# A change to a kernel

A Trainium2 kernel in Tile for eight cores. Each change is traced through the code before it is run; then its result is given, and at the end why.

## The inputs

From the reference program:

~~~python
D_MODEL = 1024
BATCH = 1
SEQ = 512
DEPTH = 2
N_EVEN = (DEPTH + 1) // 2
N_ODD = DEPTH // 2
ATTN_HEADS = 4
QK_DIM = 64
V_DIM = 2 * QK_DIM
ATTN_WIDTH = ATTN_HEADS * V_DIM
Q_BLOCK = 128
LRU_WIDTH = D_MODEL // 2
LRU_HEADS = 4
LRU_HEAD_DIM = LRU_WIDTH // LRU_HEADS
CONV_WIDTH = 4
LRU_C = 8.0
LRU_MIN_RAD = 0.9
LRU_MAX_RAD = 0.999
Q_COLS = ATTN_HEADS * 2 * QK_DIM
K_COLS = ATTN_HEADS * 2 * QK_DIM
V_COLS = ATTN_WIDTH
IN_COLS = Q_COLS + K_COLS + V_COLS + 2 * LRU_WIDTH
MIX_WIDTH = ATTN_WIDTH + LRU_WIDTH
FOURIER_GROUPS = 4
FOURIER_GROUP_DIM = D_MODEL // FOURIER_GROUPS
D_FF = -(-8 * D_MODEL // (3 * 256)) * 256
EPS = 1e-6
kernel_name = 'hybrid_diffattn_rglru_fnet_encoder'
_drawn_inputs = setup_float32
def setup_float32(seed: int = 0) -> dict:
    key = jax.random.key(0)
    ks = jax.random.split(key, 24)
    f32 = jnp.float32
    D = D_MODEL
    nrm = lambda k, shape, s: jax.random.normal(k, shape, f32) * s
    gain = lambda k, shape: 1.0 + 0.05 * jax.random.normal(k, shape, f32)
    rad2 = jax.random.uniform(ks[20], (N_EVEN, 2, LRU_WIDTH), f32,
                              LRU_MIN_RAD ** 2, LRU_MAX_RAD ** 2)
    a0 = jnp.sqrt(rad2)
    return {
        'x': jax.random.normal(ks[0], (BATCH, SEQ, D), f32),
        'ln_mix_pre': gain(ks[1], (DEPTH, D)),
        'ln_mix_post': gain(ks[2], (DEPTH, D)),
        'ln_ffn_pre': gain(ks[3], (DEPTH, D)),
        'ln_ffn_post': gain(ks[4], (DEPTH, D)),
        'w_in': nrm(ks[5], (N_EVEN, D, IN_COLS), D ** -0.5),
        'w_mix_out': nrm(ks[6], (N_EVEN, MIX_WIDTH, D), MIX_WIDTH ** -0.5),
        'lambda_q1': nrm(ks[7], (N_EVEN, QK_DIM), 0.1),
        'lambda_k1': nrm(ks[8], (N_EVEN, QK_DIM), 0.1),
        'lambda_q2': nrm(ks[9], (N_EVEN, QK_DIM), 0.1),
        'lambda_k2': nrm(ks[10], (N_EVEN, QK_DIM), 0.1),
        'attn_subln': gain(ks[11], (N_EVEN, V_DIM)),
        'conv_w': nrm(ks[12], (N_EVEN, CONV_WIDTH, LRU_WIDTH), CONV_WIDTH ** -0.5),
        'conv_b': nrm(ks[13], (N_EVEN, LRU_WIDTH), 0.01),
        'lru_w_a': nrm(ks[14], (N_EVEN, 2, LRU_HEADS, LRU_HEAD_DIM, LRU_HEAD_DIM), LRU_HEAD_DIM ** -0.5),
        'lru_b_a': nrm(ks[15], (N_EVEN, 2, LRU_WIDTH), 0.01),
        'lru_w_i': nrm(ks[16], (N_EVEN, 2, LRU_HEADS, LRU_HEAD_DIM, LRU_HEAD_DIM), LRU_HEAD_DIM ** -0.5),
        'lru_b_i': nrm(ks[17], (N_EVEN, 2, LRU_WIDTH), 0.01),
        'lru_lambda': jnp.log(a0) - jnp.log1p(-a0),
        'w_fourier_out': nrm(ks[18], (N_ODD, D, D), D ** -0.5),
        'w_ffn_gate': nrm(ks[19], (DEPTH, D, D_FF), D ** -0.5),
        'w_ffn_up': nrm(ks[21], (DEPTH, D, D_FF), D ** -0.5),
        'w_ffn_down': nrm(ks[22], (DEPTH, D_FF, D), D_FF ** -0.5),
    }
def setup_float32(seed=0):
    import zlib
    import numpy as np
    out = dict(_drawn_inputs(seed))
    spreads = {}
    factors = {'lambda_q2': 5.371,
     'lambda_k2': 26.618,
     'lru_b_a': 51.938,
     'lru_b_i': 31.575,
     'lambda_q1': 64.0,
     'lambda_k1': 64.0}
    for name, (base, spread) in spreads.items():
        noise = np.random.default_rng([zlib.crc32(name.encode()), seed]).standard_normal(out[name].shape)
        drawn = base * np.exp(spread * noise) if base else spread * noise
        out[name] = __import__('jax').numpy.asarray(drawn.astype(out[name].dtype))
    for name, factor in factors.items():
        out[name] = (out[name] * factor).astype(out[name].dtype)
    return out
def setup_inputs():
    return {k: jnp.asarray(v).astype(jnp.bfloat16) for k, v in setup_float32(0).items()}
~~~

## The kernel

This version passes the check below. Lines that stand in the diff are not repeated here, as marked.

~~~python
import numpy as np
import ml_dtypes
import concourse.bass as bass
from concourse import mybir
BF = mybir.dt.bfloat16
F32 = mybir.dt.float32
I16 = mybir.dt.int16
ACT = mybir.ActivationFunctionType
OP = mybir.AluOpType
GROUPS = [list(range(8))]
ALL = ("core_a", "core_b", "hbm")
def input_shard_spec():
    return {
        "w_ffn_gate": (None, None, ALL),
        "w_ffn_up": (None, None, ALL),
    }
def _bf(a):
    return np.ascontiguousarray(a).astype(ml_dtypes.bfloat16)
# ... lines 19 to 30 stand in the diff
    fd = np.zeros((128, 2, 2, 256))
    for c in range(2):
        fd[:, c, 0, :] = np.cos(ang)[128 * c : 128 * c + 128] / 16.0
        fd[:, c, 1, :] = -np.sin(ang)[128 * c : 128 * c + 128] / 16.0
    t["c_fd"] = _bf(fd)
    fs = np.zeros((8, 128, 4, 128))
    for c in range(8):
        s = 64 * c + np.arange(64)
        tt = 4 * p[:, None] + np.arange(4)[None, :]
        a = 2 * np.pi * ((tt[:, :, None] * s[None, None, :]) % 512) / 512.0
        fs[c, :, :, :64] = np.cos(a) / np.sqrt(512.0)
        fs[c, :, :, 64:] = np.sin(a) / np.sqrt(512.0)
    t["c_fs"] = _bf(fs)
    return t
def kernel(tc, ins, outs):
    nc = tc.nc
    with (
        tc.sbuf_pool(name="const", bufs=1) as cp,
        tc.sbuf_pool(name="wts", bufs=1) as wp,
        tc.sbuf_pool(name="work", bufs=1) as sp,
        tc.psum_pool(name="ps", bufs=1) as pp,
# ... lines 52 to 67 stand in the diff
        return nc.sync.dma_start(out=o, in_=i)
    def sload(o, i):
# ... lines 70 to 83 stand in the diff
    wv = wp.tile([128, 8, 128], BF, name="wv")
    wcol(wxr[:], head * 128 + 1536, 128)
# ... lines 86 to 99 stand in the diff
        sload(
            rows[37 + k : 38 + k, :].rearrange("o (d p) -> o d p", d=2),
# ... lines 102 to 107 stand in the diff
        src = ins[nm][0, :, :, :, :].rearrange("d h p c -> d (h p) c")
        sload(t[:], src[:, bass.ds(head * 128, 128), bass.ds(par * 64, 64)].rearrange("d p c -> p d c"))
    lam4 = cp.tile([128, 4, 64], BF, name="lam4")
    for k, nm in enumerate(("lambda_q1", "lambda_k1", "lambda_q2", "lambda_k2")):
        sload(lam4[:, k, :], ins[nm][0:1, :].to_broadcast([128, 64]))
    xres = sp.tile([128, 512], BF, name="xres")
    for h in range(2):
        sload(xres[64 * h : 64 * h + 64, :], x[0, bass.ds(pid * 64, 64), 512 * h : 512 * h + 512])
    gpost = {}
    for l in range(2):
        for nm in ("ln_mix_post", "ln_ffn_post"):
            t = cp.tile([128, 512], BF, name=f"{nm}{l}")
            for h in range(2):
# ... lines 121 to 134 stand in the diff
            src = ins[nm][l, :, :].rearrange("(k p) n -> p k n", p=128)
# ... lines 136 to 290 stand in the diff
            )
    v = sp.tile([128, 512], BF, name="v")
    def softmax_exp(i):
        pex[i] = sp.tile([128, 512], BF, name=f"pe{i}")
# ... lines 295 to 330 stand in the diff
    rrecv = sp.tile([128, 4, 64], BF, name="rrecv")
    def exchange(items):
        with tc.collective(replica_groups=GROUPS, shared_outs=[o for o, _, _ in items], sems=len(items)) as cc:
            sems = list(cc.sems)
            for (o, i, kw), rs in zip(items, sems):
                inc = cc.remote_dma_broadcast_einops(o, i, remote_sem=rs, **kw)
# ... lines 337 to 344 stand in the diff
    lv = cp.tile([128, 6], F32, name="lv")
    for k in range(2):
        ve.tensor_tensor_reduce(
# ... lines 348 to 362 stand in the diff
        ident[:, 0:64].unsqueeze(1).to_broadcast([128, 2, 64]),
        1.0,
        ident[:, 64:128].unsqueeze(1).to_broadcast([128, 2, 64]),
        OP.mult,
# ... lines 367 to 433 stand in the diff
            ve.tensor_tensor(
                snd[:].rearrange("p (j h) f -> p j h f", j=2),
                pt[:, 0:256].rearrange("p (j h f) -> p j h f", j=2, h=2),
                g.rearrange("p (h j) -> p j h", h=2)[:, 2 * c : 2 * c + 2, :].unsqueeze(3).to_broadcast([128, 2, 2, 64]),
                OP.mult,
            )
            r = sp.tile([128, 8, 4, 64], BF, name=f"rcv{l}{c}", tag=f"rcv{c}")
            rcv.append(r)
# ... lines 442 to 453 stand in the diff
                start=first,
                stop=last,
            )
        for b in range(4):
            for t in range(3):
                for kd in range(2):
                    mm(kd, t, 0, b, b == 0, False)
        hr, items = [], []
        for t in range(3):
# ... lines 463 to 469 stand in the diff
            ve.tensor_tensor(
                hs[0:m, :, :].rearrange("p s f -> p (s f)"), sg_[0:m, :], ps[1, t][0:m, :], OP.mult
            )
            r = sp.tile([128, 8, 64], BF, name=f"hr{l}{t}", tag=f"hr{t}")
            hr.append(r)
# ... lines 475 to 491 stand in the diff
    exchange(
        [
            (xg[h][:], hn[64 * h : 64 * h + 64, :], dict(repeat="R (p q) c -> S (R p) q c", sizes={"q": 4}))
# ... lines 495 to 516 stand in the diff
        else:
            act.activation(dst, psq[:], ACT.Copy)
    fT = sp.tile([128, 8, 64], BF, name="fT")
    for hf in range(2):
        psf = bank(2 + hf)
        for kk in range(4):
            k = 4 * hf + kk
            gq, e = k // 2, k % 2
            for n in range(4):
# ... lines 526 to 532 stand in the diff
                )
        dst = fT[:, 4 * hf : 4 * hf + 4, :].rearrange("p k c -> p (k c)")
        if hf == 0:
# ... lines 536 to 547 stand in the diff
        cs = slice(256 * c, 256 * c + 256)
        x4 = sp.tile([128, 256], BF, name=f"x4{c}")
        ve.scalar_tensor_tensor(x4[:], w[:, cs], r1, x3[:, cs], OP.mult, OP.add)
        o = sp.tile([128, 8, 256], BF, name=f"og{c}", tag=f"rcv{c}")
        og.append(o)
        items.append((o[:], x4[:], dict(repeat="R p c -> S p R c")))
    exchange(items)
    for c in range(2):
        for h in range(2):
            (nc.sync if h else nc.scalar).dma_start(
                out=out[0, :, 512 * h + 256 * c : 512 * h + 256 * c + 256].rearrange("(r p) c -> p r c", p=64),
                in_=og[c][64 * h : 64 * h + 64, :, :],
            )
~~~

## The check

Each version is built for the chip and then run in the instruction-level simulator with its race detector on. The run must end, and the outputs must be finite and agree with the reference within bounds. A version can fail by a data race, a semaphore race, a deadlock, NaN or inf, wrong values, a read of memory that it has not written, or a refusal by the build. The simulator fills memory that was never written with NaN and refuses most reads of bytes that still belong to an earlier tile. Tile gives a tile its slot at its first write; tiles of one tag take their slots in the order in which the code first writes them, while other ready work may be reordered; a deadlock over slots is found when the kernel is built.

## Change 1, to the kernel above

~~~diff
--- before.py
+++ after.py
@@ -19,12 +19,12 @@
 def _tables():
     p = np.arange(128)
     t = {}
-    per = np.zeros((8, 128, 257))
+    t["c_id"] = _bf(np.eye(128))
+    per = np.zeros((8, 128, 129))
     for c in range(8):
-        per[c, :, 0:128] = np.eye(128)
         for m in range(128):
-            per[c, 64 * (c % 2) + m % 64, 128 + m] = 1.0
-        per[c, :, 256] = 8.0 * 2.0 ** (-2.0 * (c // 2 + 1))
+            per[c, 64 * (c % 2) + m % 64, m] = 1.0
+        per[c, :, 128] = 8.0 * 2.0 ** (-2.0 * (c // 2 + 1))
     t["c_per"] = _bf(per)
     d = np.arange(256)
     ang = 2 * np.pi * ((d[:, None] * d[None, :]) % 256) / 256.0
@@ -52,16 +52,18 @@
         nc.allow_non_contiguous_dma(reason="small strided parameter loads"),
         nc.allow_low_precision(reason="bf16 activations"),
         tc.manual_schedule(
-            engines={mybir.EngineType.PE, mybir.EngineType.Activation, mybir.EngineType.SP}
+            engines={
+                mybir.EngineType.PE,
+                mybir.EngineType.Activation,
+                mybir.EngineType.SP,
+                mybir.EngineType.DVE,
+            }
         ),
     ):
         _emit(tc, nc, ins, outs[0], cp, wp, sp, pp)
 def _emit(tc, nc, ins, out, cp, wp, sp, pp):
     act, ve, pe, gp = nc.scalar, nc.vector, nc.tensor, nc.gpsimd
     tab = {k: nc.inline_tensor(v, name=k) for k, v in _tables().items()}
-    pid = nc.partition_id()
-    head = pid // 2
-    par = pid % 2
     def bank(k, dt=F32):
         return pp.tile([128, 512] if dt == F32 else [128, 1024], dt, name=f"bk{k}", tag=f"bk{k}")
     def load(o, i):
@@ -70,14 +72,52 @@
         return nc.gpsimd.dma_start(out=o, in_=i)
     def table(name):
         act.preload_act_table_set(name)
+    def after(later, earlier):
+        tc.add_manual_dep(
+            later.ins,
+            earlier.ins.name,
+            mybir.DependencyInfo(mybir.DependencyClass.Sync, mybir.DependencyReason.DATA),
+        )
     NLE, EXPS, SILU = "natural_log_exp_and_others", "exp_and_others", "silu_and_others"
     x = ins["x"]
     w_in = ins["w_in"]
-    xin = sp.tile([128, 4, 1024], BF, name="xin", tag="A8")
+    xin = [sp.tile([128, 1024], BF, name=f"xin{i}", tag=f"A{i}") for i in range(4)]
     for i in range(4):
-        load(xin[:, i, :], x[0, 128 * i : 128 * i + 128, :])
+        load(xin[i][:], x[0, 128 * i : 128 * i + 128, :])
+    ident = cp.tile([128, 128], BF, name="ident")
+    act.dma_start(out=ident[:], in_=tab["c_id"][:, :])
+    ident = ident[:]
+    rows0 = cp.tile([16, 128], BF, name="rows0")
+    act.dma_start(out=rows0[:], in_=ins["ln_mix_pre"][:, :].rearrange("l (c p) -> (l c) p", p=128))
+    table(NLE)
+    it = sp.tile([128, 896], mybir.dt.int32, name="it", tag="pT")
+    gp.iota(it[:], pattern=[[-1, 896]], base=384, channel_multiplier=1)
+    wz = cp.tile([128, 512], BF, name="wz")
+    ve.memset(wz[:], 0.0)
+    rows = cp.tile([64, 128], BF, name="rows")
+    ve.memset(rows[:], 0.0)
+    eps = cp.tile([128, 1], F32, name="eps")
+    ve.memset(eps[:], 1e-6)
+    onesf = cp.tile([128, 128], F32, name="onesf")
+    ve.memset(onesf[:], 1.0)
+    ones = cp.tile([128, 128], BF, name="ones")
+    ve.memset(ones[:], 1.0 / 128.0)
+    tiny = cp.tile([128, 1], F32, name="tiny")
+    ve.memset(tiny[:], 5.5e-20)
+    xr = sp.tile([128, 516], BF, name="xr")
+    ve.memset(xr[:], 0.0)
+    def warm(n, rhs=None, k=7):
+        ps = bank(k)
+        for _ in range(n):
+            if rhs is None:
+                pe.matmul(ps[:], wz[:, 0:128], wz[:], start=True, stop=True)
+            else:
+                pe.matmul(ps[:, 0 : rhs.shape[-1]], wz[:, 0:128], rhs, start=True, stop=True)
+    pid = nc.partition_id()
+    head = pid // 2
+    par = pid % 2
     def wcol(t, start, n):
-        load(t, w_in[0, :, bass.ds(start, n)].rearrange("(k p) n -> p k n", p=128))
+        return load(t, w_in[0, :, bass.ds(start, n)].rearrange("(k p) n -> p k n", p=128))
     wxr = wp.tile([128, 8, 128], BF, name="wxr")
     wqk = wp.tile([128, 8, 128], BF, name="wqk")
     wyg = wp.tile([128, 8, 64], BF, name="wyg")
@@ -86,14 +126,8 @@
     wcol(wqk[:, :, 0:64], pid * 64, 64)
     wcol(wqk[:, :, 64:128], pid * 64 + 512, 64)
     wcol(wyg[:], pid * 64 + 2048, 64)
-    wcol(wv[:], head * 128 + 1024, 128)
-    per = cp.tile([128, 257], BF, name="per")
-    sload(per[:], tab["c_per"][bass.ds(pid, 1), :, :].rearrange("o p c -> (o p) c"))
-    ident, sel = per[:, 0:128], per[:, 128:256]
-    rows = cp.tile([64, 128], BF, name="rows")
-    ve.memset(rows[:], 0.0)
-    sload(rows[0:16, :], ins["ln_mix_pre"][:, :].rearrange("l (c p) -> (l c) p", p=128))
-    sload(rows[16:32, :], ins["ln_ffn_pre"][:, :].rearrange("l (c p) -> (l c) p", p=128))
+    last_mix = wcol(wv[:], head * 128 + 1024, 128)
+    per = cp.tile([128, 129], BF, name="per")
     sload(rows[32:36, :], ins["conv_w"][0, :, bass.ds(head * 128, 128)])
     sload(rows[36:37, :], ins["conv_b"][0:1, bass.ds(head * 128, 128)])
     for k, nm in enumerate(("lru_b_a", "lru_b_i", "lru_lambda")):
@@ -102,6 +136,9 @@
             ins[nm][0:1, :, bass.ds(pid * 64, 64)],
         )
     sload(rows[40:41, :], ins["attn_subln"][0:1, :])
+    sload(rows[16:32, :], ins["ln_ffn_pre"][:, :].rearrange("l (c p) -> (l c) p", p=128))
+    sload(per[:], tab["c_per"][bass.ds(pid, 1), :, :].rearrange("o p c -> (o p) c"))
+    sel = per[:, 0:128]
     wa = wp.tile([128, 2, 64], BF, name="wa")
     wi = wp.tile([128, 2, 64], BF, name="wi")
     for t, nm in ((wa, "lru_w_a"), (wi, "lru_w_i")):
@@ -121,14 +158,14 @@
                 sload(t[64 * h : 64 * h + 64, :], ins[nm][l : l + 1, 512 * h : 512 * h + 512].to_broadcast([64, 512]))
             gpost[nm, l] = t
     wmo = {}
-    for h in range(4):
-        wmo[h] = wp.tile([128, 1024], BF, name=f"wmo{h}", tag=f"wmo{h}")
-        load(wmo[h][:], ins["w_mix_out"][0, 128 * h : 128 * h + 128, :])
     src = ins["w_mix_out"][0, 512:1024, :].rearrange("(p q) c -> p q c", q=4)
     for q in range(4):
         wmo[4 + q] = wp.tile([128, 1024], BF, name=f"wmo{4 + q}", tag=f"wmo{4 + q}")
         load(wmo[4 + q][:], src[:, q, :])
-    wg, wu, wd = {}, {}, {}
+    for h in range(4):
+        wmo[h] = wp.tile([128, 1024], BF, name=f"wmo{h}", tag=f"wmo{h}")
+        load(wmo[h][:], ins["w_mix_out"][0, 128 * h : 128 * h + 128, :])
+    wg, wu, wd = {}, {}, {0: {}, 1: {}}
     def load_gu(l):
         for nm, dct in (("w_ffn_gate", wg), ("w_ffn_up", wu)):
             t = wp.tile([128, 8, 352], BF, name=f"{nm}{l}")
@@ -136,155 +173,167 @@
             for hf in range(2):
                 load(t[:, 4 * hf : 4 * hf + 4, :], src[:, 4 * hf : 4 * hf + 4, :])
             dct[l] = t
-    def load_down(l):
-        wd[l] = {}
-        for t in range(3):
+    CH = [(t, r) for t in range(3) for r in range(8)]
+    def load_down(l, chunks, tag=None, dep=None):
+        for n, (t, r) in enumerate(chunks):
             m = 128 if t < 2 else 96
-            for r in range(8):
-                w = wp.tile([128, 1024], BF, name=f"wd{l}_{t}_{r}", tag=f"wd{t}_{r}")
-                load(w[0:m, :], ins["w_ffn_down"][l, 352 * r + 128 * t : 352 * r + 128 * t + m, :])
-                wd[l][t, r] = w
+            tg = tag[n] if tag else f"wd{t}_{r}"
+            pool = sp if tg[0] in "AC" else wp
+            w = pool.tile([128, 1024], BF, name=f"wd{l}_{t}_{r}", tag=tg)
+            ld = load(w[0:m, :], ins["w_ffn_down"][l, 352 * r + 128 * t : 352 * r + 128 * t + m, :])
+            if dep is not None:
+                after(ld, dep)
+            wd[l][t, r] = w
     load_gu(0)
-    load_down(0)
-    fs = wp.tile([128, 4, 128], BF, name="fs")
-    load(fs[:], tab["c_fs"][bass.ds(pid, 1), :, :, :].rearrange("o p q c -> (o p) q c"))
-    fd = wp.tile([128, 2, 2, 256], BF, name="fd")
-    load(fd[:], tab["c_fd"][:, :, :, :])
-    load_gu(1)
-    table(NLE)
-    eps = cp.tile([128, 1], F32, name="eps")
-    ve.memset(eps[:], 1e-6)
-    ones = cp.tile([128, 128], BF, name="ones")
-    ve.memset(ones[:], 1.0 / 128.0)
-    it = sp.tile([128, 1024], mybir.dt.int32, name="it", tag="pT")[:, 0:896]
-    gp.iota(it, pattern=[[-1, 896]], base=384, channel_multiplier=1)
+    load_down(0, CH[:5])
     def rsqrt(o, v, scale=1.0, bias=None):
         act.activation(o, v, ACT.Ln, bias=eps[:] if bias is None else bias, scale=scale)
-        act.activation(o, o, ACT.Exp, scale=-0.5)
-    hnT = sp.tile([128, 8, 512], BF, name="hnT", tag="C8")
-    xs = sp.tile([128, 4, 1024], BF, name="xs", tag="B8")
+        return act.activation(o, o, ACT.Exp, scale=-0.5)
+    hnT = [sp.tile([128, 8, 256], BF, name=f"hnT{h}", tag=f"C{h}") for h in range(2)]
     jka = sp.tile([128, 512], BF, name="jka")
     jkd = sp.tile([128, 512], BF, name="jkd")
     ssq = sp.tile([128, 2, 4], F32, name="ssq")
     r0 = sp.tile([128, 4], F32, name="r0")
-    pts = [bank(k, BF) for k in range(4)]
+    pts = [[bank(2 * h + c, BF) for c in range(2)] for h in range(2)]
+    bias = cp.tile([128, 896], F32, name="bias")
+    ve.scalar_tensor_tensor(bias[:], it[:], -1.0, it[:], OP.mult, OP.min)
+    warm(8)
+    def stats(i):
+        act.activation(jka[:], xin[i][:, 0:512], ACT.Square, accum_out=ssq[:, 0, i : i + 1])
+        ve.tensor_tensor_reduce(
+            jkd[:], xin[i][:, 512:1024], xin[i][:, 512:1024], 1.0, 0.0, OP.mult, OP.add, ssq[:, 1, i : i + 1]
+        )
+    def tpose(i):
+        for k in range(8):
+            o = 256 * (k % 4) + 128 * (i % 2)
+            pe.transpose(pts[i // 2][k // 4][:, o : o + 128], xin[i][:, 128 * k : 128 * k + 128], ident)
+    cols0 = cp.tile([128, 16], F32, name="cols0")
+    gmix = [cols0[:, 0:8], cols0[:, 8:16]]
+    def evac(h):
+        for k in range(4):
+            act.activation(
+                hnT[h][:, k, :], pts[h][0][:, 256 * k : 256 * k + 256], ACT.Copy, scale=gmix[0][:, k : k + 1]
+            )
+        ve.tensor_tensor(
+            hnT[h][:, 4:8, :],
+            pts[h][1][:].rearrange("p (k t) -> p k t", k=4),
+            gmix[0][:, 4:8].unsqueeze(2).to_broadcast([128, 4, 256]),
+            OP.mult,
+        )
+    stats(0)
+    tpose(0)
+    pc = bank(7, BF)
+    pe.transpose(pc[:, 0:16], rows0[:], ident[0:16, 0:16])
+    ve.tensor_copy(cols0[:], pc[:, 0:16])
+    stats(1)
+    tpose(1)
+    evac(0)
+    tpose(2)
+    stats(2)
+    tpose(3)
+    evac(1)
+    stats(3)
+    ve.tensor_tensor(ssq[:, 0, :], ssq[:, 0, :], ssq[:, 1, :], OP.add)
+    rsqrt(r0[:], ssq[:, 0, :], 1.0 / 1024.0)
+    dg = sp.tile([128, 4, 128], F32, name="dg", tag="xnB")
     for i in range(4):
-        act.activation(jka[:], xin[:, i, 0:512], ACT.Square, accum_out=ssq[:, 0, i : i + 1])
-        ve.tensor_tensor_reduce(
-            jkd[:], xin[:, i, 512:1024], xin[:, i, 512:1024], 1.0, 0.0, OP.mult, OP.add, ssq[:, 1, i : i + 1]
-        )
-        ve.tensor_tensor(ssq[:, 0, i : i + 1], ssq[:, 0, i : i + 1], ssq[:, 1, i : i + 1], OP.add)
-        rsqrt(r0[:, i : i + 1], ssq[:, 0, i : i + 1], 1.0 / 1024.0)
-        ve.tensor_scalar(xs[:, i, :], xin[:, i, :], r0[:, i : i + 1], None, OP.mult)
+        ve.tensor_scalar(dg[:, i, :], ident, r0[:, i : i + 1], None, OP.mult)
+    def proj(w, m, ps, h):
         for k in range(8):
-            pe.transpose(
-                pts[k // 2][:, 512 * (k % 2) + 128 * i : 512 * (k % 2) + 128 * i + 128],
-                xs[:, i, 128 * k : 128 * k + 128],
-                ident,
-            )
-    pc = bank(4, BF)
+            pe.matmul(ps[0:m, 256 * h : 256 * h + 256], w[:, k, :], hnT[h][:, k, :], start=(k == 0), stop=(k == 7))
+    ps_xr, ps_qk = bank(4), bank(5)
+    proj(wxr, 128, ps_xr, 0)
+    proj(wqk, 128, ps_qk, 0)
+    proj(wxr, 128, ps_xr, 1)
+    ps_b = bank(7)
+    pe.matmul(ps_b[:], onesf[:], dg[:].rearrange("p a b -> p (a b)"), start=True, stop=True)
+    rB = sp.tile([128, 512], F32, name="rB", tag="xnA")
+    act.activation(rB[:], ps_b[:], ACT.Copy)
+    pc = bank(0, BF)
     pe.transpose(pc[:, 0:64], rows[:], ident[0:64, 0:64])
     cols = cp.tile([128, 64], F32, name="cols")
     ve.tensor_copy(cols[:], pc[:, 0:64])
-    gmix = [cols[:, 0:8], cols[:, 8:16]]
     gffn = [cols[:, 16:24], cols[:, 24:32]]
     cwf, cbf, lf, subg = cols[:, 32:36], cols[:, 36:37], cols[:, 37:40], cols[:, 40:41]
-    for k in range(8):
-        src = pts[k // 2][:, 512 * (k % 2) : 512 * (k % 2) + 512]
-        if k % 3 == 0:
-            act.activation(hnT[:, k, :], src, ACT.Copy, scale=gmix[0][:, k : k + 1])
-        else:
-            ve.tensor_scalar(hnT[:, k, :], src, gmix[0][:, k : k + 1], None, OP.mult)
+    diag = cp.tile([128, 4, 128], BF, name="diag")
+    for jj in range(4):
+        ve.tensor_scalar(diag[:, jj, :], ident, cwf[:, jj : jj + 1], None, OP.mult)
+    ve.tensor_tensor(xr[:, 2:514], ps_xr[:], rB[:], OP.mult)
+    proj(wqk, 128, ps_qk, 1)
     hb = cp.tile([128, 2], F32, name="hb")
-    ve.tensor_scalar(hb[:], lf[:, 0:2], 0.5, None, OP.mult)
     la = cp.tile([128, 4], F32, name="la")
     ls4 = cp.tile([128, 2], F32, name="ls4")
+    ve.tensor_scalar(hb[:], lf[:, 0:2], 0.5, None, OP.mult)
     ve.tensor_scalar(la[:, 0:1], lf[:, 2:3], 0.0, None, OP.min)
     ve.scalar_tensor_tensor(la[:, 1:2], la[:, 0:1], 2.0, lf[:, 2:3], OP.mult, OP.subtract)
     act.activation(la[:, 1:2], la[:, 1:2], ACT.Exp)
     act.activation(la[:, 1:2], la[:, 1:2], ACT.Ln, bias=1.0)
+    table(EXPS)
+    kT = sp.tile([64, 512], BF, name="kT")
+    qT = sp.tile([64, 512], BF, name="qT")
+    ve.tensor_tensor(kT[:], ps_qk[64:128, :], rB[64:128, :], OP.mult)
+    ve.tensor_tensor(qT[:], ps_qk[0:64, :], rB[0:64, :], OP.mult)
     ve.tensor_sub(ls4[:, 0:1], la[:, 0:1], la[:, 1:2])
     ve.tensor_scalar(ls4[:, 1:2], ls4[:, 0:1], -4.0, None, OP.mult)
     ve.tensor_scalar(ls4[:, 0:1], ls4[:, 0:1], 4.0, None, OP.mult)
-    table(EXPS)
-    diag = cp.tile([128, 4, 128], BF, name="diag")
-    for jj in range(4):
-        ve.tensor_scalar(diag[:, jj, :], ident, cwf[:, jj : jj + 1], None, OP.mult)
-    def proj(w, m, bk):
-        ps = bank(bk)
-        for k in range(8):
-            pe.matmul(ps[0:m, :], w[:, k, :], hnT[:, k, :], start=(k == 0), stop=(k == 7))
-        return ps
-    ps_xr = proj(wxr, 128, 4)
-    xr = sp.tile([128, 516], BF, name="xr")
-    ve.memset(xr[:], 0.0)
-    ve.tensor_copy(xr[:, 2:514], ps_xr[:])
-    ps_qk = proj(wqk, 128, 5)
-    qT = sp.tile([64, 512], BF, name="qT")
-    kT = sp.tile([64, 512], BF, name="kT")
+    slope = cp.tile([128, 1], F32, name="slope")
+    ve.tensor_copy(slope[:], per[:, 128:129])
+    ve.tensor_scalar(bias[:], bias[:], slope[:, 0:1], None, OP.mult)
     ps_c = bank(6)
     for jj in range(4):
         pe.matmul(ps_c[:], diag[:, jj, :], xr[:, jj : jj + 512], start=(jj == 0), stop=(jj == 3))
     xc = sp.tile([128, 512], BF, name="xc")
-    act.activation(qT[:], ps_qk[0:64, :], ACT.Copy)
     act.activation(xc[:], ps_c[:], ACT.Identity, bias=cbf)
-    ve.tensor_copy(kT[:], ps_qk[64:128, :])
-    ps_yg = proj(wyg, 64, 0)
+    mx = sp.tile([128, 4], F32, name="mx")
+    sm = sp.tile([128, 4], F32, name="sm")
+    pn, pex, s = {}, {}, {}
+    def score(i):
+        ps_s = bank(i)
+        pe.matmul(ps_s[:], qT[:, 128 * i : 128 * i + 128], kT[:], start=True, stop=True)
+        s[i] = sp.tile([128, 512], F32, name=f"s{i}", tag=f"s{i}")
+        ve.tensor_tensor_reduce(
+            s[i][:], ps_s[:], bias[:, 384 - 128 * i : 896 - 128 * i], 1.0, -3.0e38, OP.add, OP.max, mx[:, i : i + 1]
+        )
+        ve.tensor_scalar(mx[:, i : i + 1], mx[:, i : i + 1], -0.125, None, OP.mult)
     def gate(w0, w1, bk):
         ps = bank(bk)
         pe.matmul(ps[0:64, :], w0, xc[:], start=True, stop=True)
         pe.matmul(ps[64:128, :], w1, xc[:, ::-1], start=True, stop=True)
         return ps
-    ps_r = gate(wa[:, 0, :], wa[:, 1, :], 1)
-    ps_i = gate(wi[:, 0, :], wi[:, 1, :], 2)
-    ps_x2 = gate(sel[:, 0:64], sel[:, 64:128], 3)
+    score(0)
+    score(1)
+    ps_r = gate(wa[:, 0, :], wa[:, 1, :], 4)
+    ps_i = gate(wi[:, 0, :], wi[:, 1, :], 5)
+    ps_x2 = gate(sel[:, 0:64], sel[:, 64:128], 6)
     tr = sp.tile([128, 512], F32, name="tr")
     ti = sp.tile([128, 512], F32, name="ti")
     av = sp.tile([128, 512], F32, name="av")
     th = sp.tile([128, 512], F32, name="th")
     a2 = sp.tile([128, 512], F32, name="a2")
+    y = sp.tile([64, 512], F32, name="y")
     y2 = sp.tile([64, 512], F32, name="y2")
     gl = sp.tile([64, 512], F32, name="gl")
     C = [slice(0, 256), slice(256, 512)]
-    act.activation(y2[:], ps_yg[0:64, :], ACT.Square)
-    for c in C:
-        act.activation(tr[:, c], ps_r[:, c], ACT.Tanh, bias=hb[:, 0:1], scale=0.5)
-    for c in C:
-        act.activation(th[:, c], tr[:, c], ACT.Tanh, bias=ls4[:, 1:2], scale=ls4[:, 1:2])
+    act.activation(tr[:], ps_r[:], ACT.Tanh, bias=hb[:, 0:1], scale=0.5)
+    act.activation(av[:], tr[:], ACT.Exp, bias=ls4[:, 0:1], scale=ls4[:, 0:1])
+    act.activation(th[:], tr[:], ACT.Tanh, bias=ls4[:, 1:2], scale=ls4[:, 1:2])
     act.activation(ti[:], ps_i[:], ACT.Tanh, bias=hb[:, 1:2], scale=0.5)
+    score(2)
+    ps_yg = bank(7)
+    proj(wyg, 64, ps_yg, 0)
+    proj(wyg, 64, ps_yg, 1)
+    ve.tensor_tensor(a2[:], av[:], av[:], OP.mult)
+    score(3)
+    ve.tensor_tensor(y[:], ps_yg[0:64, :], rB[0:64, :], OP.mult)
+    act.activation(y2[:], y[:], ACT.Square)
+    ve.scalar_tensor_tensor(th[:], a2[:], 1.0, th[:], OP.add, OP.mult)
     gp.tensor_scalar(y2[:], y2[:], 0.044715, 1.0, OP.mult, OP.add)
-    ve.tensor_tensor(y2[:], y2[:], ps_yg[0:64, :], OP.mult)
-    act.activation(y2[:], y2[:], ACT.Tanh, scale=0.7978845608028654)
-    ve.scalar_tensor_tensor(gl[:], y2[:], 1.0, ps_yg[0:64, :], OP.add, OP.mult)
-    table(NLE)
-    for c in C:
-        act.activation(av[:, c], tr[:, c], ACT.Exp, bias=ls4[:, 0:1], scale=ls4[:, 0:1])
-    for c in C:
-        ve.tensor_tensor(a2[:, c], av[:, c], av[:, c], OP.mult)
-        ve.scalar_tensor_tensor(th[:, c], a2[:, c], 1.0, th[:, c], OP.add, OP.mult)
-    ve.scalar_tensor_tensor(ti[:], ti[:], 1.0, ps_x2[:], OP.add, OP.mult)
-    bias = cp.tile([128, 896], F32, name="bias")
-    slope = cp.tile([128, 1], F32, name="slope")
-    ve.tensor_copy(slope[:], per[:, 256:257])
-    ve.tensor_scalar(bias[:], it, slope[:, 0:1], None, OP.mult)
-    ve.scalar_tensor_tensor(bias[:], bias[:], -1.0, bias[:], OP.mult, OP.min)
-    mx = sp.tile([128, 4], F32, name="mx")
-    sm = sp.tile([128, 4], F32, name="sm")
-    pn, pex, s = {}, {}, {}
-    for i in range(4):
-        ps_s = bank((4, 5, 6, 4)[i])
-        pe.matmul(ps_s[:], qT[:, 128 * i : 128 * i + 128], kT[:], start=True, stop=True)
-        s[i] = sp.tile([128, 512], F32, name=f"s{i}")
-        ve.tensor_tensor_reduce(
-            s[i][:], ps_s[:], bias[:, 384 - 128 * i : 896 - 128 * i], 1.0, -3.0e38, OP.add, OP.max, mx[:, i : i + 1]
-        )
-        ve.tensor_scalar(mx[:, i : i + 1], mx[:, i : i + 1], -0.125, None, OP.mult)
-    ps_v = bank(5)
+    ps_v = bank(0)
     for i in range(4):
         for k in range(8):
             pe.matmul(
                 ps_v[:, 128 * i : 128 * i + 128],
-                hnT[:, k, 128 * i : 128 * i + 128],
+                hnT[i // 2][:, k, 128 * (i % 2) : 128 * (i % 2) + 128],
                 wv[:, k, :],
                 start=(k == 0),
                 stop=(k == 7),
@@ -295,36 +344,60 @@
         act.activation(
             pex[i][:], s[i][:], ACT.Exp, bias=mx[:, i : i + 1], scale=0.125, accum_out=sm[:, i : i + 1]
         )
+    def softmax_norm(i):
         ve.reciprocal(sm[:, i : i + 1], sm[:, i : i + 1])
         pn[i] = sp.tile([128, 512], BF, name=f"pn{i}")
         ve.tensor_scalar(pn[i][:], pex[i][:], sm[:, i : i + 1], None, OP.mult)
+    pT = sp.tile([128, 4, 512], BF, name="pT", tag="pT")
+    def p_trans(i):
+        pt = bank((1, 2, 3, 4)[i], BF)
+        for kc in range(4):
+            pe.transpose(pt[:, 128 * kc : 128 * kc + 128], pn[i][:, 128 * kc : 128 * kc + 128], ident)
+        return pt
+    def p_evac(i, pt):
+        ve.tensor_copy(pT[:, :, 128 * i : 128 * i + 128], pt[:, 0:512].rearrange("p (k q) -> p k q", k=4))
     softmax_exp(0)
-    act.activation(v[:], ps_v[:], ACT.Copy)
+    ve.tensor_tensor(y2[:], y2[:], y[:], OP.mult)
+    act.activation(y2[:], y2[:], ACT.Tanh, scale=0.7978845608028654)
+    table(NLE)
+    ve.scalar_tensor_tensor(ti[:], ti[:], 1.0, ps_x2[:], OP.add, OP.mult)
+    softmax_norm(0)
+    pt0 = p_trans(0)
+    ve.scalar_tensor_tensor(gl[:], y2[:], 1.0, y[:], OP.add, OP.mult)
+    sq = sp.tile([128, 512], F32, name="sq", tag="a2")
+    hh = sp.tile([128, 512], F32, name="hh", tag="tr")
+    for n, c in enumerate(C):
+        act.activation(sq[:, c], th[:, c], ACT.Ln, scale=0.25, bias=tiny[:])
+        act.activation(sq[:, c], sq[:, c], ACT.Exp, scale=0.5)
     softmax_exp(1)
-    LN_FLOOR = 5.5e-20
-    sq = sp.tile([128, 512], F32, name="sq", tag="a2")
-    for c in C:
-        ve.tensor_scalar(th[:, c], th[:, c], 0.25, LN_FLOOR, OP.mult, OP.max)
-        act.activation(sq[:, c], th[:, c], ACT.Ln)
-        act.activation(sq[:, c], sq[:, c], ACT.Exp, scale=0.5)
+    softmax_exp(2)
+    softmax_exp(3)
+    p_evac(0, pt0)
+    for n, c in enumerate(C):
         ve.tensor_tensor(sq[:, c], sq[:, c], ti[:, c], OP.mult)
-    hh = sp.tile([128, 512], F32, name="hh", tag="tr")
-    ve.tensor_tensor_scan(hh[:], av[:], sq[:], 0.0, OP.mult, OP.add)
+        ve.tensor_tensor_scan(
+            hh[:, c], av[:, c], sq[:, c], 0.0 if n == 0 else hh[:, 255:256], OP.mult, OP.add
+        )
+    softmax_norm(1)
+    pt1 = p_trans(1)
+    for i in range(4):
+        act.activation(v[:, 128 * i : 128 * i + 128], ps_v[:, 128 * i : 128 * i + 128], ACT.Copy, scale=r0[:, i : i + 1])
     hs_ = sp.tile([64, 512], F32, name="hs_", tag="ti")
     ve.tensor_tensor(hs_[:], hh[0:64, :], hh[64:128, ::-1], OP.add)
+    softmax_norm(2)
+    pt2 = p_trans(2)
     rsend = sp.tile([64, 8, 64], BF, name="rsend")
     ve.scalar_tensor_tensor(rsend[:].rearrange("p s f -> p (s f)"), hs_[:], 0.5, gl[:], OP.mult, OP.mult)
-    softmax_exp(2)
-    softmax_exp(3)
-    pT = sp.tile([128, 4, 512], BF, name="pT")
+    softmax_norm(3)
+    pt3 = p_trans(3)
+    p_evac(1, pt1)
+    p_evac(2, pt2)
+    p_evac(3, pt3)
+    ps_o = bank(5)
     for i in range(4):
-        pt = bank((4, 6, 0, 1)[i], BF)
+        q = slice(128 * i, 128 * i + 128)
         for kc in range(4):
-            pe.transpose(pt[:, 128 * kc : 128 * kc + 128], pn[i][:, 128 * kc : 128 * kc + 128], ident)
-        ve.tensor_copy(pT[:, :, 128 * i : 128 * i + 128], pt[:, 0:512].rearrange("p (k q) -> p k q", k=4))
-    ps_o = bank(2)
-    for kc in range(4):
-        pe.matmul(ps_o[:], v[:, 128 * kc : 128 * kc + 128], pT[:, kc, :], start=(kc == 0), stop=(kc == 3))
+            pe.matmul(ps_o[:, q], v[:, 128 * kc : 128 * kc + 128], pT[:, kc, q], start=(kc == 0), stop=(kc == 3))
     osend = sp.tile([128, 8, 64], BF, name="osend")
     act.activation(osend[:].rearrange("p s f -> p (s f)"), ps_o[:], ACT.Copy)
     orecv = sp.tile([128, 8, 64], BF, name="orecv")
@@ -337,8 +410,8 @@
                 cc.wait_inc(rs, inc, acquire=[o])
     exchange(
         [
+            (rrecv[:], rsend[:], dict(rearrange="R (p q) S f -> S (R p) q f", sizes={"q": 4})),
             (orecv[:], osend[:], dict(rearrange="R p S f -> S p R f")),
-            (rrecv[:], rsend[:], dict(rearrange="R (p q) S f -> S (R p) q f", sizes={"q": 4})),
         ]
     )
     lt = cp.tile([128, 64], F32, name="lt")
@@ -348,15 +421,6 @@
             lt[:], lam4[:, 2 * k, :], lam4[:, 2 * k + 1, :], 1.0, 0.0, OP.mult, OP.add, lv[:, k : k + 1]
         )
     act.activation(lv[:, 0:2], lv[:, 0:2], ACT.Exp)
-    ve.scalar_tensor_tensor(lv[:, 2:3], lv[:, 0:1], 0.2, lv[:, 1:2], OP.add, OP.subtract)
-    ve.tensor_scalar(lv[:, 3:4], lv[:, 2:3], -1.0, None, OP.mult)
-    ve.tensor_tensor(lv[:, 3:4], lv[:, 3:4], lv[:, 2:3], OP.max)
-    ve.tensor_scalar(lv[:, 3:4], lv[:, 3:4], 1.0, None, OP.max)
-    ve.reciprocal(lv[:, 3:4], lv[:, 3:4])
-    ve.scalar_tensor_tensor(lv[:, 4:5], lv[:, 2:3], -1.0, lv[:, 3:4], OP.mult, OP.mult)
-    ve.scalar_tensor_tensor(lv[:, 5:6], lv[:, 3:4], 1e-6, lv[:, 3:4], OP.mult, OP.mult)
-    sg = cp.tile([128, 1], F32, name="sg")
-    ve.tensor_scalar(sg[:], subg, 0.8, None, OP.mult)
     pair = cp.tile([128, 128], F32, name="pair")
     ve.scalar_tensor_tensor(
         pair[:].rearrange("p (a b) -> p a b", a=2),
@@ -367,67 +431,89 @@
         OP.add,
     )
     ve.tensor_scalar(pair[:], pair[:], 1.0 / 1024.0, None, OP.mult)
+    sg = cp.tile([128, 1], F32, name="sg")
+    ve.tensor_scalar(sg[:], subg, 0.8, None, OP.mult)
+    ve.scalar_tensor_tensor(lv[:, 2:3], lv[:, 0:1], 0.2, lv[:, 1:2], OP.add, OP.subtract)
+    ve.tensor_scalar(lv[:, 3:4], lv[:, 2:3], -1.0, None, OP.mult)
+    ve.tensor_tensor(lv[:, 3:4], lv[:, 3:4], lv[:, 2:3], OP.max)
+    ve.tensor_scalar(lv[:, 3:4], lv[:, 3:4], 1.0, None, OP.max)
+    ve.reciprocal(lv[:, 3:4], lv[:, 3:4])
+    ve.scalar_tensor_tensor(lv[:, 4:5], lv[:, 2:3], -1.0, lv[:, 3:4], OP.mult, OP.mult)
+    ve.scalar_tensor_tensor(lv[:, 5:6], lv[:, 3:4], 1e-6, lv[:, 3:4], OP.mult, OP.mult)
+    S0 = sp.tile([128, 1], F32, name="S0")
+    act.activation(jka[:], xres[:], ACT.Square, accum_out=S0[:])
+    ps_0 = bank(6)
+    pe.matmul(ps_0[:, 0:1], pair[:], S0[:], start=True, stop=True)
+    s2 = sp.tile([128, 1], F32, name="s2_in")
+    ve.tensor_copy(s2[:], ps_0[:, 0:1])
+    def coltile(ps, lhsT, w, first, last):
+        for c in range(2):
+            for h in range(2):
+                pe.matmul(
+                    ps[c][64 * h : 64 * h + 64, 0:256],
+                    lhsT,
+                    w[:, 512 * h + 256 * c : 512 * h + 256 * c + 256],
+                    start=first,
+                    stop=last,
+                )
+    ps_m = [bank(4), bank(5)]
+    warm(8)
+    for k in range(4):
+        coltile(ps_m, rrecv[:, k, :], wmo[4 + k], k == 0, False)
     od = sp.tile([128, 4, 64], F32, name="od")
     ov = orecv[:].rearrange("p (h m) f -> p h m f", m=2)
-    ve.tensor_scalar(od[:], ov[:, :, 1, :], lv[:, 4:5], None, OP.mult)
+    od0 = ve.tensor_scalar(od[:], ov[:, :, 1, :], lv[:, 4:5], None, OP.mult)
     ve.scalar_tensor_tensor(od[:], ov[:, :, 0, :], lv[:, 3:4], od[:], OP.mult, OP.add)
+    load_down(0, CH[5:14], dep=od0)
     osq = sp.tile([128, 256], BF, name="osq")
     act.activation(osq[:], od[:].rearrange("p h f -> p (h f)"), ACT.Square)
     ps_n = bank(3)
     pe.matmul(ps_n[:, 0:256], ones[:], osq[:], start=True, stop=True)
+    warm(3, osq[:])
     orr = sp.tile([128, 256], F32, name="orr")
     rsqrt(orr[:], ps_n[:, 0:256], bias=lv[:, 5:6])
     on = sp.tile([128, 256], BF, name="on")
     ve.scalar_tensor_tensor(on[:], od[:].rearrange("p h f -> p (h f)"), sg[:], orr[:], OP.mult, OP.mult)
-    def coltile(ps, lhsT, w, first, last):
-        pe.matmul(ps[0:64, :], lhsT, w[:, 0:512], start=first, stop=last)
-        pe.matmul(ps[64:128, :], lhsT, w[:, 512:1024], start=first, stop=last)
-    ps_m = bank(4)
     for k in range(4):
-        coltile(ps_m, on[:, 64 * k : 64 * k + 64], wmo[k], k == 0, False)
-    for k in range(4):
-        coltile(ps_m, rrecv[:, k, :], wmo[4 + k], False, k == 3)
-    wf = []
-    for k in range(8):
-        t = wp.tile([128, 1024], BF, name=f"wf{k}", tag=f"wmo{k}")
-        load(t[:], ins["w_fourier_out"][0, 128 * k : 128 * k + 128, :])
-        wf.append(t)
-    load_down(1)
-    def sumsq(src, o):
-        act.activation(jka[:], src, ACT.Square, accum_out=o)
-    def row_phase(ps, g, xold, s0, name, bk, last=False):
+        coltile(ps_m, on[:, 64 * k : 64 * k + 64], wmo[k], False, k == 3)
+    def row_phase(ps, g, xold, s2, name, last=False):
+        H = [slice(0, 256), slice(256, 512)]
         S = sp.tile([128, 4], F32, name="S_" + name)
-        sumsq(ps[:], S[:, 0:1])
         w = sp.tile([128, 512], F32, name="w_row", tag="s3")
-        ve.tensor_tensor(w[:], ps[:], g[:], OP.mult)
-        psr = bank(bk)
+        act.activation(jka[:, 0:256], ps[1][:, 0:256], ACT.Square, accum_out=S[:, 1:2])
+        ve.tensor_tensor(w[:, H[0]], ps[0][:, 0:256], g[:, H[0]], OP.mult)
+        act.activation(jka[:, 0:256], ps[0][:, 0:256], ACT.Square, accum_out=S[:, 0:1])
+        ve.tensor_tensor(w[:, H[1]], ps[1][:, 0:256], g[:, H[1]], OP.mult)
+        psr, psq = bank(3), bank(7)
         sc = sp.tile([128, 8], F32, name="sc_" + name)
-        n = 1
-        if not last:
-            ve.tensor_copy(S[:, 3:4], s0)
-            ve.tensor_tensor_reduce(jkd[:], w[:], xold[:], 2.0, 0.0, OP.mult, OP.add, S[:, 1:2])
-            sumsq(w[:], S[:, 2:3])
-            n = 4
-        pe.matmul(psr[:, 0:n], pair[:], S[:, 0:n], start=True, stop=True)
         r1 = sc[:, 0:1]
+        pe.matmul(psr[:, 0:1], pair[:], S[:, 0:1], start=True, stop=False)
+        pe.matmul(psr[:, 0:1], pair[:], S[:, 1:2], start=False, stop=True)
+        if last:
+            rsqrt(r1, psr[:, 0:1])
+            return w, r1
+        act.activation(jka[:], w[:], ACT.Square, accum_out=S[:, 3:4])
+        ve.tensor_tensor_reduce(jkd[:], w[:], xold[:], 2.0, 0.0, OP.mult, OP.add, S[:, 2:3])
+        warm(4, wz[:], k=6)
+        pe.matmul(psq[:, 0:2], pair[:], S[:, 2:4], start=True, stop=True)
+        warm(5, jkd[:], k=6)
         rsqrt(r1, psr[:, 0:1])
-        if last:
-            return w, r1
-        ve.tensor_copy(sc[:, 4:7], psr[:, 1:4])
+        ve.tensor_copy(sc[:, 4:6], psq[:, 0:2])
         ve.scalar_tensor_tensor(sc[:, 1:2], sc[:, 5:6], r1, sc[:, 4:5], OP.mult, OP.add)
-        ve.scalar_tensor_tensor(sc[:, 2:3], sc[:, 1:2], r1, sc[:, 6:7], OP.mult, OP.add)
+        ve.scalar_tensor_tensor(sc[:, 2:3], sc[:, 1:2], r1, s2, OP.mult, OP.add)
         rsqrt(sc[:, 3:4], sc[:, 2:3])
         xn = sp.tile([128, 512], F32, name="xn_" + name, tag={"m0": "xnA", "f0": "xnB", "m1": "xnA"}[name])
-        ve.scalar_tensor_tensor(xn[:], w[:], r1, xold[:], OP.mult, OP.add)
-        return xn, sc[:, 3:4]
-    def ffn(l, xn, r2, bk_t):
+        for h in H:
+            ve.scalar_tensor_tensor(xn[:, h], w[:, h], r1, xold[:, h], OP.mult, OP.add)
+        return xn, sc[:, 3:4], sc[:, 2:3]
+    def ffn(l, xn, r2, hook):
         g = gffn[l]
         hn = sp.tile([128, 512], BF, name=f"hnf{l}", tag="hn")
         rcv, items = [], []
         for c in range(2):
             cs = slice(256 * c, 256 * c + 256)
             ve.tensor_scalar(hn[:, cs], xn[:, cs], r2, None, OP.mult)
-            pt = bank(bk_t[c], BF)
+            pt = bank(c, BF)
             for j in range(2):
                 pe.transpose(pt[:, 128 * j : 128 * j + 128], hn[:, 256 * c + 128 * j : 256 * c + 128 * j + 128], ident)
             snd = sp.tile([128, 4, 64], BF, name=f"snd{l}{c}", tag=f"snd{c}")
@@ -442,12 +528,13 @@
             items.append((r[:], snd[:], dict(repeat="R p k f -> S p R k f")))
         exchange(items)
         table(SILU)
+        warm(8, hn[:], k=6)
         ps = {(kd, t): bank(2 * t + kd) for t in range(3) for kd in range(2)}
         M = (128, 128, 96)
         W = (wg[l], wu[l])
         def mm(kd, t, c, b, first, last):
             k = 4 * (b % 2) + 2 * c + b // 2
-            pe.matmul(
+            return pe.matmul(
                 ps[kd, t][0 : M[t], :],
                 W[kd][:, k, 128 * t : 128 * t + M[t]],
                 rcv[c][:, :, b, :],
@@ -463,7 +550,9 @@
             m = M[t]
             for kd in range(2):
                 for b in range(4):
-                    mm(kd, t, 1, b, False, b == 3)
+                    i = mm(kd, t, 1, b, False, b == 3)
+                    if t == kd == b == 0:
+                        hook(i)
             sg_ = sp.tile([128, 512], F32, name=f"sg{l}{t}", tag=f"s{t}")
             act.activation(sg_[0:m, :], ps[0, t][0:m, :], ACT.Silu)
             hs = sp.tile([128, 8, 64], BF, name=f"hs{l}{t}", tag=f"hs{t}")
@@ -475,17 +564,33 @@
             items.append((r[0:m, :, :], hs[0:m, :, :], dict(rearrange="R p S f -> S p R f")))
         exchange(items)
         table(NLE)
-        pd = bank(6)
+        pd = [bank(6), bank(7)]
         for t in range(3):
             for r in range(8):
                 coltile(pd, hr[t][0 : M[t], r, :], wd[l][t, r][0 : M[t], :], t == 0 and r == 0, t == 2 and r == 7)
         return pd
-    S0 = sp.tile([128, 4], F32, name="S0")
-    sumsq(xres[:], S0[:, 0:1])
-    x1, r2 = row_phase(ps_m, gpost["ln_mix_post", 0], xres, S0[:, 0:1], "m0", 5)
-    pd = ffn(0, x1, r2, (0, 1))
-    sumsq(x1[:], S0[:, 1:2])
-    x2, r2 = row_phase(pd, gpost["ln_ffn_post", 0], x1, S0[:, 1:2], "f0", 5)
+    wf = []
+    fs = wp.tile([128, 4, 128], BF, name="fs")
+    fd = wp.tile([128, 2, 2, 256], BF, name="fd")
+    def hook0(i):
+        load_down(0, CH[14:], dep=i)
+        load(fs[:], tab["c_fs"][bass.ds(pid, 1), :, :, :].rearrange("o p q c -> (o p) q c"))
+        load(fd[:], tab["c_fd"][:, :, :, :])
+        for k in range(8):
+            t = wp.tile([128, 1024], BF, name=f"wf{k}", tag=f"wmo{k}")
+            load(t[:], ins["w_fourier_out"][0, 128 * k : 128 * k + 128, :])
+            wf.append(t)
+        load_gu(1)
+        load_down(1, CH[:4], tag=["A0", "A1", "A2", "A3"])
+    def hook1(i):
+        pass
+    x1, r2, s2 = row_phase(ps_m, gpost["ln_mix_post", 0], xres, s2, "m0")
+    pd = ffn(0, x1, r2, hook0)
+    fdg = [sp.tile([128, 4, 2, 256], BF, name=f"fdg{h}", tag=f"C{h}") for h in range(2)]
+    for k in range(8):
+        ve.tensor_scalar(fdg[k // 4][:, k % 4, :, :], fd[:, k % 2, :, :], gmix[1][:, k : k + 1], None, OP.mult)
+    load_down(1, CH[4:12])
+    x2, r2, s2 = row_phase(pd, gpost["ln_ffn_post", 0], x1, s2, "f0")
     hn = sp.tile([128, 512], BF, name="hnm", tag="hn")
     ve.tensor_scalar(hn[:], x2[:], r2, None, OP.mult)
     xg = [sp.tile([128, 4, 512], BF, name=f"xg{h}", tag=f"rcv{h}") for h in range(2)]
@@ -495,22 +600,21 @@
             for h in range(2)
         ]
     )
-    sumsq(x2[:], S0[:, 2:3])
-    fdg = sp.tile([128, 8, 2, 256], BF, name="fdg", tag="B8")
-    for k in range(8):
-        ve.tensor_scalar(fdg[:, k, :, :], fd[:, k % 2, :, :], gmix[1][:, k : k + 1], None, OP.mult)
+    warm(8, hn[:])
     pqT = sp.tile([128, 8, 128], BF, name="pqT")
     for h in range(2):
         psq = bank(h)
         for j in range(4):
             for q in range(4):
-                pe.matmul(
+                i = pe.matmul(
                     psq[:, 128 * j : 128 * j + 128],
                     xg[h][:, q, 128 * j : 128 * j + 128],
                     fs[:, q, :],
                     start=(q == 0),
                     stop=(q == 3),
                 )
+                if h == 1 and j == 0 and q == 0:
+                    load_down(1, CH[12:], dep=i)
         dst = pqT[:, 4 * h : 4 * h + 4, :].rearrange("p k c -> p (k c)")
         if h == 0:
             ve.tensor_copy(dst, psq[:])
@@ -526,7 +630,7 @@
                 c, cs = n // 2, n % 2
                 pe.matmul(
                     psf[:, 64 * kk : 64 * kk + 64],
-                    fdg[:, 2 * gq + c, cs, 128 * e : 128 * e + 128],
+                    fdg[gq // 2][:, 2 * (gq % 2) + c, cs, 128 * e : 128 * e + 128],
                     pqT[:, 2 * gq + c, 64 * cs : 64 * cs + 64],
                     start=(n == 0),
                     stop=(n == 3),
@@ -536,12 +640,12 @@
             ve.tensor_copy(dst, psf[:, 0:256])
         else:
             act.activation(dst, psf[:, 0:256], ACT.Copy)
-    ps_f = bank(4)
+    ps_f = [bank(4), bank(5)]
     for k in range(8):
         coltile(ps_f, fT[:, k, :], wf[k], k == 0, k == 7)
-    x3, r2 = row_phase(ps_f, gpost["ln_mix_post", 1], x2, S0[:, 2:3], "m1", 5)
-    pd = ffn(1, x3, r2, (0, 1))
-    w, r1 = row_phase(pd, gpost["ln_ffn_post", 1], x3, None, "f1", 5, last=True)
+    x3, r2, s2 = row_phase(ps_f, gpost["ln_mix_post", 1], x2, s2, "m1")
+    pd = ffn(1, x3, r2, hook1)
+    w, r1 = row_phase(pd, gpost["ln_ffn_post", 1], x3, None, "f1", last=True)
     items = []
     og = []
     for c in range(2):
~~~

### Trace

1. Hunks in order.
- `_tables`: identity moves to `c_id`; `c_per` becomes 129 wide, with sel at 0:128 and slope at 128.
- DVE joins the manually ordered engines.
- Head: `xin` splits into tags A0–A3; the constants `wz`, `onesf` and `tiny`, `warm` (bank 7 by default) and `after` are new; `pid` moves down.
- Loads: `rows0` is separate, `per` comes later, `wmo` order is swapped, and `load_down` takes chunks, tags and a dependency.
- Norm and projections: `hnT` holds x·g without r0 in tags C0/C1; `rB` (xnA) and `dg` (xnB) carry r0.
- Gates, softmax, scan: banks reassigned, scan in two pieces, floor replaced by `tiny`.
- Exchange order, `coltile` over two banks, `row_phase` with a carried `s2`, hooks, `fdg` in C0/C1.

2. Does every moved constant have a writer? `rows` is zeroed, then loaded at 16:41; rows 0:16 stay zero and `cols[:,0:16]` has no reader, since `gmix` comes from `cols0`. `rows0` [16,128] transposed with `ident[0:16, 0:16]` gives [128,16]. `cols0` is copied before `evac(0)`. `slope` reads `per[:, 128:129]`, which matches the table's 129 columns. Closed.

3. Is deferring r0 algebraically right? `dg[p,i,b]` is ident[p,b]·r0[p,i]; ones-transposed times it gives r0[b,i] at column 128i+b on every partition. That is token order, since `xin[i]` holds tokens 128i to 128i+127. `xr`, `kT`, `qT` and `y` multiply by `rB`; `v` uses `scale=r0[:, i : i + 1]`, with tokens on its partitions. All four uses of `hnT` are scaled. `kT` reads PSUM 64:128 with `rB[64:128]`, so its two inputs share a start quadrant. No DVE instruction here takes two PSUM tensors.

4. Accumulation bits. `proj` writes half 0 of bank 4 with k=0..7, then half 1 starts. The Trainium skill's PSUM page says a start clears bits over the bank, not data. Half 0 is complete by then, so nothing is lost; the same holds for `ps_qk`, `ps_yg` and `ps_v`. `ps_o` finishes all four kc for one q before the next. `ps_m[c]` has its two halves on partitions 0:64 and 64:128, different quadrants, each opened by `rrecv` k=0 and closed by `on` k=3. `psr` opens with S0 and adds S1 to the same column.

5. Bank chains, each with the last reader of the former tile.
- Bank 0: pts (evac 0), pc (`cols`), score 0 (s0 reduce), `ps_v` (v copies), ffn pt.
- Bank 1: pts (evac 0), score 1, p_trans 0.
- Banks 2 and 3: pts (evac 1), scores 2 and 3, p_trans 1 and 2; bank 3 then holds `ps_n` and `psr`.
- Bank 4: ps_xr (xr), ps_r (tr), p_trans 3 (p_evac 3), ps_m.
- Bank 5: ps_qk (qT), ps_i (ti), ps_o (osend), ps_m.
- Bank 6: ps_c (xc), ps_x2 (ti product), ps_0 (s2), warm, pd.
- Bank 7: warm, pc, ps_b (rB), ps_yg (y), warm, psq, pd.
In each, the last read is emitted ahead of the next first write.

6. Can `row_phase` for f0 block, where `ps` is banks 6 and 7? `warm(4, wz[:], k=6)` must wait for `ps[0]` to be read, and psq in bank 7 for `ps[1]`. The squares and w products reading them are emitted earlier and need nothing from that warm. In the last call the code returns before writing `psq`; since a slot is given at first write, the unused tile takes none.

7. Does in-order DVE close a cycle? DVE runs evac, `dg`, `cols`, `xr`, `kT`. PE runs proj, `ps_b` (needs `dg`), then the `rows` transpose. No PE step waits on a later DVE step. Later, DVE runs scores 0 to 2, a2, score 3, y. PE has scores 0 and 1, the gates, score 2, yg, score 3. ACT supplies av from `ps_r`. `y2` passes DVE y, ACT square, GpSimd, DVE product, ACT tanh, DVE gl, forward only. p_trans(0) needs norm 0, and `p_evac(0)` comes after. The scan's second piece reads `hh[:, 255:256]`, written by the first; the vector page warns that program order alone does not make this safe, but Tile tracks the read and generates the semaphore.

8. SP order and tags. `CH[5:14]` waits on `od0`; `od0` needs the exchange and lam4, neither fed by those loads. Hook 0 waits on the first c=1 matmul, whose gate weights were loaded by `load_gu(0)`. It loads chunks 14..23, so with 0..4 and 5..13 all 24 are present for `pd`. `wf` needs `wmo` released, and mixing precedes ffn. A0–A3 are 2048 bytes each and `xin` is finished. For layer 1, chunks 0..3 go to A tags, 4..11 reuse `wd` slots after ffn 0's down product, and 12..23 follow. `fdg` is 4·2·256·2 = 4096 bytes, as is `hnT[h]`; its index `[gq // 2][:, 2 * (gq % 2) + c]` maps k=2gq+c correctly.

9. Are the argument order and missing `reason` of `add_manual_dep` faults? The language material names a from-instruction, a to-name and a reason; it does not say whether the reason may be omitted. The code intends the load to wait. This residual builder risk cannot be settled from printed lines.

10. Does the carried `s2` outlive its slot? `s2` is `sc[:, 2:3]` of `sc_m0`, read after `sc_f0` is written. If tags followed the variable `sc`, this would deadlock. `load_gu` makes gate and up weights both as variable `t` in a one-buffer pool and keeps both live, so an explicit name sets the tag. Names `sc_m0`, `sc_f0` and `sc_m1` differ. The formula gives s2 + 2r·wx + r²·w², the mean square of xn. x1 in xnA and x2 in xnB alternate, and `rB` and `dg` are finished earlier.

11. Range. th comes from tanh of s·(1+tr) with s positive, hence non-negative; `0.25*th + 5.5e-20` stays positive for Ln. `table(EXPS)` covers Exp and Tanh, NLE covers Ln and Exp. The bias becomes −|it| times slope, equal to the former value for a positive slope.

12. Space: tag B8 (8 KiB) disappears. Additions are `y` at 2 KiB, `wz` at 1 KiB and small constants, so the total falls.

13. No fault follows from the printed lines. The riskiest access is the late read of `s2`, closed by the distinct `sc_` names; after that, the reuse of banks 6 and 7 in `row_phase`, closed by the earlier reads. The forecast is a pass, with some doubt left over the manual dependencies.

Verdict before the run: it passes the check (chance of passing: 80 in 100).

### Result

The version passed the check.

## Why change 1 passed

A near version deadlocked:

~~~text
concourse.bass_interp.DeadlockException: Deadlock detected!
Tile s1_384 (needed by I-385, InstCustomDveAnt from kernel.py::294) is waiting for a slot of tag 's1' (without tag= or offset=, a tile's tag is its name) of pool 'work' (bufs=1); all of that tag's slots are held by rB_329.
If the tiles on a line above must be live at the same time, raise bufs= for their tag or give some of them another tag.
Core 0, ins I-386, InstTensorScalarPtr from kernel.py::297 deadlocked waiting for instruction I-385, InstCustomDveAnt from kernel.py::294 to complete in instruction I-386
[cut]
~~~

From that version to this one:

~~~diff
--- before.py
+++ after.py
@@ -236,5 +236,5 @@
     ve.tensor_tensor(ssq[:, 0, :], ssq[:, 0, :], ssq[:, 1, :], OP.add)
     rsqrt(r0[:], ssq[:, 0, :], 1.0 / 1024.0)
-    dg = sp.tile([128, 4, 128], F32, name="dg", tag="s0")
+    dg = sp.tile([128, 4, 128], F32, name="dg", tag="xnB")
     for i in range(4):
         ve.tensor_scalar(dg[:, i, :], ident, r0[:, i : i + 1], None, OP.mult)
@@ -248,5 +248,5 @@
     ps_b = bank(7)
     pe.matmul(ps_b[:], onesf[:], dg[:].rearrange("p a b -> p (a b)"), start=True, stop=True)
-    rB = sp.tile([128, 512], F32, name="rB", tag="s1")
+    rB = sp.tile([128, 512], F32, name="rB", tag="xnA")
     act.activation(rB[:], ps_b[:], ACT.Copy)
     pc = bank(0, BF)
~~~

The place most easily broken is the slot that holds `rB`. Its last reader is `ve.tensor_tensor(y[:], ps_yg[0:64, :], rB[0:64, :], OP.mult)`, emitted after `score(0)` to `score(3)`. `name="rB", tag="xnA"` keeps it right: the next tile of that tag is `xn_m0`, first written in `row_phase` after all four readers of `rB` (`xr`, `kT`, `qT`, `y`).

The near version had `tag="s1"`. In `score(1)` the reduce writes `s[1]`, which needs that tag's only slot. The message says tile s1_384, needed by I-385, waits for a slot of tag 's1' held by rB_329. The change puts `mybir.EngineType.DVE` among the manually ordered engines, so the `y` product, later on the same queue, cannot run ahead of the reduce. The slot is freed by an instruction queued behind the one that waits for it. I-386, by its place the `mx` scaling that follows, waits on I-385.

The deciding rule, that a slot is freed only after its tile's last reader and that a tag with `bufs=1` has one, comes from the message together with the code's emission order.

The trace in hindsight. Step 10 carries the deciding fact in one clause, "`rB` and `dg` are finished earlier", with the xnA/xnB alternation. Step 7 lists "scores 0 to 2, a2, score 3, y", the order that makes an `s1` slot fatal, but never asks which tag `rB` may hold across the scores. Step 13 names the late read of `s2` as riskiest instead, so the real risk is closed only in passing.

The pass settles step 9's doubt that the builder may refuse the call without `reason`; what the dependency's direction does on a chip is not run. The message confirms step 10's inference: without `tag=` or `offset=`, a tile's tag is its name.

To carry over. When a long-lived tile borrows a `bufs=1` tag and its readers' engine is placed under manual order, check that its last reader is emitted before the first write of the tag's next tile.
